# A change to a kernel

A Trainium2 kernel in Tile for eight cores. Each change is traced through the code before it is run; then its result is given, and at the end why.

## The inputs

From the reference program:

~~~python
D_MODEL = 1024
BATCH = 1
SEQ = 2048
DEPTH = 1
MIX_WIDTH = D_MODEL
GLA_WIDTH = MIX_WIDTH // 2
GMLP_WIDTH = MIX_WIDTH - GLA_WIDTH
GLA_HEADS = 4
GLA_DV = GLA_WIDTH // GLA_HEADS
GLA_DK = GLA_DV // 2
GLA_KEY_WIDTH = GLA_HEADS * GLA_DK
GLA_LOWRANK = 16
GLA_TAU = 16.0
GLA_CHUNK = 64
GMLP_GROUPS = 4
GMLP_GROUP_DIM = GMLP_WIDTH // GMLP_GROUPS
GMLP_CHUNK = 128
D_FF = int(math.ceil(8 * D_MODEL / 3 / 256) * 256)
EPS = 1e-6
PROJ_SIZES = [GLA_KEY_WIDTH, GLA_KEY_WIDTH, GLA_WIDTH, GLA_WIDTH,
              GLA_LOWRANK, GLA_LOWRANK, 2 * GMLP_WIDTH]
PROJ_WIDTH = sum(PROJ_SIZES)
PROJ_SPLITS = [int(v) for v in np.cumsum(PROJ_SIZES)[:-1]]
kernel_name = "hybrid_gla_gmlp_encoder_block"
_first_inputs = setup_float32
_narrow_inputs = setup_float32
~~~

The reference program's inputs, by name, type and shape, before any split over the cores:

~~~text
x: bfloat16 [1, 2048, 1024]
norm1_g: bfloat16 [1, 1024]
w_in: bfloat16 [1, 1024, 2592]
w_decay_f: bfloat16 [1, 16, 256]
b_decay_f: bfloat16 [1, 256]
w_decay_b: bfloat16 [1, 16, 256]
b_decay_b: bfloat16 [1, 256]
gla_norm_g: bfloat16 [1, 512]
gmlp_ln_g: bfloat16 [1, 512]
gmlp_ln_b: bfloat16 [1, 512]
w_spatial: bfloat16 [1, 4, 128, 128]
b_spatial: bfloat16 [1, 4, 128]
w_out: bfloat16 [1, 1024, 1024]
norm2_g: bfloat16 [1, 1024]
w_gate: bfloat16 [1, 1024, 2816]
w_up: bfloat16 [1, 1024, 2816]
w_down: bfloat16 [1, 2816, 1024]
final_norm_g: bfloat16 [1024]
~~~

## The kernel

This version passes the check below. Parts that the changes do not touch are left out, as marked.

~~~python
import numpy as np
import ml_dtypes
from contextlib import ExitStack
from concourse import bass, mybir
from concourse.libnrt import (
    PhysicalAddress,
    get_dma_mask_from_physical,
    logical_to_physical_core_id,
)
BF = mybir.dt.bfloat16
F32 = mybir.dt.float32
U16 = mybir.dt.uint16
ACT = mybir.ActivationFunctionType
ALU = mybir.AluOpType
ENG = mybir.EngineType
EPS = 1e-6
NW = 18
def input_shard_spec():
    return {"x": (None, ("core_a", "core_b", "hbm"), None)}
def _core_tables():
    m = np.ones((8, 2, 8, 8), np.float32)
    v = np.zeros((8, 2, 8), np.float32)
    for r in range(8):
        for j in range(8):
            v[r, 0, j] = j < r
            v[r, 1, j] = j > r
            for i in range(8):
                m[r, 0, j, i] = not j < i < r
                m[r, 1, j, i] = not r < i < j
    return np.concatenate([m.reshape(8, 128), v.reshape(8, 16)], axis=1)
def _constants():
    s = np.arange(128)[:, None]
    t = np.arange(128)[None, :]
# ... lines 34 to 38 left out
    ex = np.zeros((128, 2, 2, 8))
    cm = [(s[:, 0] <= 63) * 1.0, (s[:, 0] >= 64) * 1.0]
    for d in range(2):
        near, far = (0, 1) if d == 0 else (1, 0)
# ... lines 43 to 52 left out
def kernel(tc, ins, outs):
# ... lines 54 to 56 left out
    sy, act, dve, pe, pool = nc.sync, nc.scalar, nc.vector, nc.tensor, nc.gpsimd
# ... lines 58 to 61 left out
    with ExitStack() as es:
        es.enter_context(tc.manual_schedule(engines={ENG.PE, ENG.Activation, ENG.DVE, ENG.Pool, ENG.SP}))
        cst = es.enter_context(tc.sbuf_pool(name="cst", bufs=1))
# ... lines 65 to 68 left out
        ga = ga_cm.__enter__()
        ps = es.enter_context(tc.psum_pool(name="ps", bufs=6))
        psh = es.enter_context(tc.psum_pool(name="psh", bufs=2))
        def P(shape=(128, 512), dtype=F32, hold=False):
            pl = psh if hold else ps
            return pl.tile(list(shape), dtype, name="hold" if hold else "mm")
        xs = wk.tile([128, 2, 1024], BF, name="xs")
        warm = cst.tile([128, 512], BF, name="warm")
        dve.memset(warm[:], 0.0)
        cb = cst.tile([128, 544], BF, name="cb")
        gv_rows = cst.tile([24, 128], BF, name="gv_rows")
        wdec = cst.tile([97, 512], BF, name="wdec")
        dve.memset(wdec[:], 0.0)
        ident = cst.tile([128, 128], BF, name="ident")
# ... lines 83 to 89 left out
        w_in = ins["w_in"][0]
        def follow(ld, after):
            if after is not None:
                tc.add_manual_dep(ld.ins, after.ins.name, mybir.DependencyInfo(
                    mybir.DependencyClass.Sync, mybir.DependencyReason.DATA), reason="exchange first")
        def load_cols(w, c0, after=None):
            t = wp.tile([128, 8, 256], BF, name="w")
            follow(sy.dma_start(
                out=t[:], in_=w[:, c0 : c0 + 256].rearrange("(k p) n -> p k n", p=128)
            ), after)
            return t
        def load_wide(w, k0, c0, nk=4, nn=512, after=None):
            t = wp.tile([128, nk, nn], BF, name="w")
            follow(sy.dma_start(
                out=t[:],
                in_=w[k0 * 128 : (k0 + nk) * 128, c0 : c0 + nn].rearrange("(k p) n -> p k n", p=128),
            ), after)
            return t
        wv = []
        wlr = cst.tile([128, 8, 32], BF, name="wlr")
        for h in range(2):
            t = wp.tile([128, 4, 512], BF, name="w")
            wv.append(t)
            for k2 in range(2):
                r0 = 512 * h + 256 * k2
                sy.dma_start(out=t[:, 2 * k2 : 2 * k2 + 2, :],
                             in_=w_in[r0 : r0 + 256, 512:1024].rearrange("(k p) n -> p k n", p=128))
                if h == 0 and k2 == 0:
                    sy.dma_start(out=wlr[:], in_=w_in[:, 1536:1568].rearrange("(k p) n -> p k n", p=128))
        sy.dma_start(out=cb[:], in_=consts[:, :])
        wkk = load_cols(w_in, 256)
        wq = load_cols(w_in, 0)
        wsp = cst.tile([128, 4, 128], BF, name="wsp")
        bsp = cst.tile([128, 512], BF, name="bsp")
        lnb = cst.tile([128, 512], BF, name="lnb")
        sy.dma_start(out=wsp[:], in_=ins["w_spatial"][0].rearrange("g i j -> i g j"))
        sy.dma_start(out=lnb[:], in_=ins["gmlp_ln_b"][:, :].to_broadcast([128, 512]))
        sy.dma_start(out=bsp[:], in_=ins["b_spatial"][:, :, :].rearrange("l g i -> l (g i)").to_broadcast([128, 512]))
        pool.dma_start(out=wdec[0:16, 0:256], in_=ins["w_decay_f"][0])
        pool.dma_start(out=wdec[16:32, 256:512], in_=ins["w_decay_b"][0])
        pool.dma_start(out=wdec[96:97, 0:256], in_=ins["b_decay_f"][:, :])
        pool.dma_start(out=wdec[96:97, 256:512], in_=ins["b_decay_b"][:, :])
        ex0 = ga.tile([128, 8], U16, name="ex0")
        ev0 = ga.tile([128, 8, 8], U16, name="ev0")
        ex = ga.tile([128, 512], U16, name="ex")
        ev = ga.tile([128, 8, 512], U16, name="ev")
        cx = ExitStack()
        cc = cx.enter_context(tc.collective(replica_groups=groups, sems=2, shared_outs=[ev0[:], ev[:]]))
        pool.dma_start(out=gv_rows[8:16, :], in_=ins["norm2_g"][:, :].rearrange("l (k p) -> (l k) p", p=128))
        pool.dma_start(out=gv_rows[16:20, :], in_=ins["gla_norm_g"][:, :].rearrange("l (k p) -> (l k) p", p=128))
        pool.dma_start(out=gv_rows[20:24, :], in_=ins["gmlp_ln_g"][:, :].rearrange("l (k p) -> (l k) p", p=128))
        tab = cst.tile([128, 144], F32, name="tab")
        pool.dma_start(out=tab[:], in_=table[bass.ds(pid, 1), :].to_broadcast([128, 144]))
        wgv = [load_wide(w_in, 4 * h, 2080) for h in range(2)]
        wgu = [load_cols(w_in, 1568 + 256 * h) for h in range(2)]
        dmat = [cb[:, 0:128], cb[:, 128:256]]
        msk = cb[:, 256:512].rearrange("p (d t) -> p d t", d=2)
        excol = cb[:, 512:544].rearrange("p (n d c) -> p n d c", n=2, d=2)
        onesb = cst.tile([128, 128], BF, name="onesb")
        dve.memset(onesb[:], 1.0)
        epst = cst.tile([128, 1], F32, name="epst")
        dve.memset(epst[:], EPS)
        lnq = cst.tile([128, 1], F32, name="lnq")
        dve.memset(lnq[:], float(np.log(0.125)))
        sameb = {}
        for u in (64, 32):
            sameb[u] = cst.tile([128, u], BF, name=f"same{u}")
        same = cst.tile([128, 4, 32], F32, name="same")
        mh = cst.tile([128, 1], F32, name="mh")
        dve.memset(mh[:], -0.5)
        mark = cst.tile([1, 1], F32, name="mark")
        lrT = cst.tile([97, 256], BF, name="lrT")
        dve.memset(lrT[96:97, :], 1.0)
        def same_tokens():
            for u in (64, 32):
                dve.tensor_copy(sameb[u][:], ident[:, 0:u])
                for b in range(1, 128 // u):
                    dve.tensor_add(sameb[u][:], sameb[u][:], ident[:, b * u : (b + 1) * u])
            dve.tensor_copy(same[:], sameb[32][:].rearrange("p (o t) -> p o t", o=1).to_broadcast([128, 4, 32]))
        wps = P()
        def spin(n):
            for _ in range(n):
                pe.matmul(wps[:], warm[:, 0:128], warm[:], start=True, stop=True)
        spin(5)
        junk = wk.tile([128, 1024], BF, name="junk")
        lo, hi = slice(0, 512), slice(512, 1024)
        def sumsq_act(dst, src, cs):
            act.activation(junk[:, cs], src, ACT.Square, accum_out=dst)
        rs1 = wk.tile([128, 2], F32, name="rs1")
        dg1 = wk.tile([128, 2, 128], BF, name="dg1")
# ... lines 180 to 182 left out
        g1 = cst.tile([128, 8], F32, name="g1")
        dve.tensor_copy(g1[:], g1_ps[:])
        hT = ga.tile([128, 8, 256], BF, name="hT")
        xT = wk.tile([128, 8, 256], BF, name="xT")
        tps = {}
        for t in range(2):
            ts = slice(t * 128, (t + 1) * 128)
            for half in range(2):
                pt = tps[t, half] = P((128, 4, 128))
                for kk in range(4):
                    k = 4 * half + kk
                    pe.matmul(pt[:, kk, :], xs[:, t, k * 128 : (k + 1) * 128], ident[:], start=True, stop=True)
                if (t, half) != (0, 1):
                    ks = slice(4 * half, 4 * half + 4)
                    dve.tensor_tensor(hT[:, ks, ts], pt[:],
                                      g1[:, ks].rearrange("p (k o) -> p k o", o=1).to_broadcast([128, 4, 128]), ALU.mult)
                else:
                    for kk in range(4):
                        act.mul(hT[:, 4 + kk, ts], pt[:, kk, :], g1[:, 4 + kk : 5 + kk])
        sumsq_act(rs1[:, 1:2], xs[:, 1, :], slice(0, 1024))
        act.activation(rs1[:], rs1[:], ACT.Ln, bias=epst[:], scale=1.0 / 1024)
        act.activation(rs1[:], rs1[:], ACT.Exp, scale=-0.5)
        dve.tensor_copy(xT[:, 0:4, 0:128], tps[0, 0][:])
        for t in range(2):
            dve.tensor_scalar(dg1[:, t, :], ident[:], rs1[:, t : t + 1], None, ALU.mult)
        dve.tensor_copy(xT[:, 0:4, 128:256], tps[1, 0][:])
        for t in range(2):
            act.copy(xT[:, 4:8, t * 128 : (t + 1) * 128], tps[t, 1][:])
        for g in range(1, 3):
            act.copy(wdec[32 * g : 32 * g + 32, :], wdec[0:32, :])
        def fm(pt, w, h, src=None):
            src = hN if src is None else src
            for k in range(8):
                pe.matmul(pt[:, h, :], w[:, k, h * 128 : (h + 1) * 128], src[:, k, :],
                          start=k == 0, stop=k == 7)
        def tm(w2, t, pt, ks=range(8), src=None):
            src = hN if src is None else src
            for k in ks:
                pe.matmul(pt[:], src[:, k, t * 128 : (t + 1) * 128], w2[k // 4][:, k % 4, :],
                          start=k == 0, stop=k == 7)
            return pt
        v_ps = [P(hold=True) for _ in range(2)]
        for t in range(2):
            tm(wv, t, v_ps[t], range(2), hT)
        lr_ps = P((96, 256))
        for k in range(8):
            pe.matmul(lr_ps[32 * (k % 3) : 32 * (k % 3) + 32, :], wlr[:, k, :], hT[:, k, :], start=k < 3, stop=k >= 5)
        for t in range(2):
            tm(wv, t, v_ps[t], range(2, 4), hT)
        rr = wk.tile([128, 256], BF, name="rr")
        r_ps = P((128, 256))
        for t in range(2):
            pe.matmul(r_ps[:, t * 128 : (t + 1) * 128], onesb[:], dg1[:, t, :], start=True, stop=True)
        dve.tensor_copy(rr[:], r_ps[:])
        dve.tensor_tensor(lrT[0:96, :], lr_ps[:], rr[0:96, :], ALU.mult)
        hN = ga.tile([128, 8, 256], BF, name="hN")
        for k in range(0, 8, 4):
            dve.tensor_tensor(hN[:, k : k + 4, :], hT[:, k : k + 4, :],
                              rr[:].rearrange("p (o t) -> p o t", o=1).to_broadcast([128, 4, 256]), ALU.mult)
        rr2 = rr[:].rearrange("p (o t) -> p o t", o=1).to_broadcast([128, 2, 256])
        tm(wv, 0, v_ps[0], range(4, 8), hT)
        tm(wv, 1, v_ps[1], range(4, 6), hT)
        z_ps = []
        for n in range(2):
            zt = P()
            pe.matmul(zt[:], lrT[:, n * 128 : (n + 1) * 128], wdec[:], start=True, stop=True)
            z_ps.append(zt)
        tm(wv, 1, v_ps[1], range(6, 8), hT)
        k_ps = P((128, 2, 256))
        for h in range(2):
            fm(k_ps, wkk, h, hT)
        q_ps = P((128, 2, 256))
        fm(q_ps, wq, 0)
        wspT = cst.tile([128, 4, 128], BF, name="wspT")
        wspT_ps = P((128, 4, 128), BF)
        for g in range(4):
            pe.transpose(wspT_ps[:, g, :], wsp[:, g, :], ident[:])
        fm(q_ps, wq, 1)
        kr = ga.tile([128, 2, 256], BF, name="kr")
        qr = ga.tile([128, 2, 256], BF, name="qr")
        ab = ga.tile([128, 2, 512], F32, name="ab")
        la = ga.tile([128, 2, 512], BF, name="la")
        for n in range(2):
            act.activation(ab[:, n, :], z_ps[n][:], ACT.Abs)
        for n in range(2):
            act.activation(ab[:, n, :], ab[:, n, :], ACT.Exp, scale=-1.0)
        for n in range(2):
            act.activation(ab[:, n, :], ab[:, n, :], ACT.Ln, bias=1.0)
            dve.scalar_tensor_tensor(la[:, n, :], z_ps[n][:], 0.0, ab[:, n, :], ALU.min, ALU.subtract)
        v_sb = ga.tile([128, 2, 512], BF, name="v_sb")
        for t in range(2):
            act.mul(v_sb[:, t, :], v_ps[t][:], rs1[:, t : t + 1])
        dve.tensor_tensor(kr[:], k_ps[:], rr2, ALU.mult)
        dve.tensor_copy(wspT[:], wspT_ps[:])
        dve.tensor_copy(qr[:], q_ps[:])
        xp_ps = P((128, 4, 8))
        cum = []
        for n in range(2):
            ct = P((128, 4, 128))
            for dp in range(4):
                pe.matmul(ct[:, dp, :], la[:, n, dp * 128 : (dp + 1) * 128], dmat[dp // 2], start=True, stop=True)
            cum.append(ct)
        for dp in range(4):
            for n in range(2):
                pe.matmul(xp_ps[:, dp, 0:6], la[:, n, dp * 128 : (dp + 1) * 128], excol[:, n, dp // 2, 0:6],
                          start=n == 0, stop=n == 1)
        e1 = ga.tile([128, 2, 512], BF, name="e1")
        e2 = ga.tile([128, 2, 512], BF, name="e2")
        ea = ga.tile([128, 4, 6], F32, name="ea")
        kt = ga.tile([128, 2, 4, 128], BF, name="kt")
        qt = ga.tile([128, 2, 4, 128], BF, name="qt")
        def both_dirs(p, n):
            return p[:, :, n * 128 : (n + 1) * 128].rearrange("p (o r) t -> p o r t", o=1).to_broadcast([128, 2, 2, 128])
        def four(a):
            return a.rearrange("p (d r t) -> p d r t", d=2, r=2)
        for n in range(2):
            act.activation(e2[:, n, :], cum[n][:].rearrange("p a t -> p (a t)"), ACT.Exp, scale=-1.0 / 16)
            if n == 0:
                act.activation(ea[:], xp_ps[:, :, 0:6], ACT.Exp, scale=1.0 / 16)
                dve.tensor_copy(ex0[:].bitcast(F32), ea[:, :, 5:6].rearrange("p a o -> p (a o)"))
                inc0 = cc.remote_dma_broadcast_einops(ev0[:], ex0[:], remote_sem=cc.sems[0], repeat="R p f -> S p R f")
                cc.wait_inc(cc.sems[0], inc0, acquire=[ev0[:]])
                whg = [load_cols(w_in, 1024, after=pool.memset(mark[:], 0.0))]
        for n in range(2):
            dve.tensor_tensor(kt[:, n].rearrange("p (d r) t -> p d r t", d=2), both_dirs(kr, n),
                              four(e2[:, n, :]), ALU.mult)
        for n in range(2):
            act.activation(e1[:, n, :], cum[n][:].rearrange("p a t -> p (a t)"), ACT.Exp, bias=lnq[:],
                           scale=1.0 / 16)
        gv_ps = [P()]
        tm(wgv, 0, gv_ps[0], range(4))
        gvt = cst.tile([128, 24], F32, name="gvt")
        glah = cst.tile([128, 4], F32, name="glah")
        qg = cst.tile([128, 4, 128], F32, name="qg")
        q_g = P((128, 4, 128))
        for g in range(4):
            pe.matmul(q_g[:, g, :], lnb[:, g * 128 : (g + 1) * 128], wspT[:, g, :], start=True, stop=True)
        dve.tensor_tensor(qg[:].rearrange("p g i -> p (g i)"), q_g[:].rearrange("p g i -> p (g i)"), bsp[:], ALU.add)
        tm(wgv, 0, gv_ps[0], range(4, 8))
        kct = ga.tile([128, 2, 4, 128], BF, name="kct")
        for n in range(2):
            kp = P((128, 4, 128), BF)
            for dp in range(4):
                pe.transpose(kp[:, dp, :], kt[:, n, dp, :], ident[:])
            dve.tensor_copy(kct[:, n], kp[:])
        act.preload_act_table_set("gelu_and_others")
        vn = ga.tile([128, 2, 512], BF, name="vn")
        z = [rot.tile([128, 512], F32, name="zg") for _ in range(2)]
        ba = [rot.tile([128, 2], F32, name="ba") for _ in range(2)]
        rv = [rot.tile([128, 1], F32, name="rv") for _ in range(2)]
        def gate_stats(t):
            act.activation(z[t][:], gv_ps[t][:], ACT.Gelu)
        def gate_moments(t):
            bs = rot.tile([128, 6], F32, name="bs")
            dve.bn_stats(bs[:], z[t][:])
            dve.bn_aggr(ba[t][:], bs[:])
            pool.tensor_scalar(rv[t][:], ba[t][:, 1:2], EPS, None, ALU.add)
            pool.tensor_tensor(rv[t][:], rv[t][:], mh[:], ALU.pow)
        def gate_norm(t):
            dve.tensor_scalar(vn[:, t, :], z[t][:], ba[t][:, 0:1], rv[t][:], ALU.subtract, ALU.mult)
        for n in range(2):
            dve.tensor_tensor(qt[:, n].rearrange("p (d r) t -> p d r t", d=2), both_dirs(qr, n),
                              four(e1[:, n, :]), ALU.mult)
        gate_stats(0)
        gv_ps.append(P())
        tm(wgv, 1, gv_ps[1], range(2))
        st = []
        for n in range(2):
            s_ = P((128, 4, 128), hold=True)
            for dp in range(4):
                for hp in range(2):
                    h = 2 * (dp % 2) + hp
                    pe.matmul(s_[hp * 64 : hp * 64 + 64, dp, :], kct[:, n, dp, hp * 64 : hp * 64 + 64],
                              v_sb[:, n, h * 128 : (h + 1) * 128], start=True, stop=True)
            st.append(s_)
        tm(wgv, 1, gv_ps[1], range(2, 8))
        sx = ga.tile([128, 4, 128], BF, name="sx")
        s0 = ga.tile([128, 4, 128], F32, name="s0")
        e3 = ex[:].bitcast(BF).rearrange("p (a v) -> p a v", v=128)
        for dp in range(4):
            act.mul(s0[:, dp, :], st[0][:, dp, :], ea[:, dp, 2:3])
            dve.scalar_tensor_tensor(e3[:, dp, :], st[1][:, dp, :], ea[:, dp, 3:4], s0[:, dp, :], ALU.mult, ALU.add)
        gvt_ps = P((128, 24), BF)
        pe.transpose(gvt_ps[:], gv_rows[:], ident[0:24, 0:24])
        act.copy(gvt[:], gvt_ps[:])
        act.mul(glah[:], gvt[:, 16:20], 0.5)
        inc1 = cc.remote_dma_broadcast_einops(ev[:], ex[:], remote_sem=cc.sems[1], repeat="R p f -> S p R f")
        sent = pool.memset(mark[:], 0.0)
        qn = ga.tile([128, 4, 128], BF, name="qn")
        for dp in range(4):
            near = dp // 2
            pool.tensor_scalar(qn[:, dp, :], qt[:, near, dp, :], ea[:, dp, near : near + 1], None, ALU.mult)
        w_out = ins["w_out"][0]
        whg.append(load_cols(w_in, 1280, after=sent))
        wo = {}
        for c in (2, 3, 0, 1):
            wo[c] = load_wide(w_out, 2 * c, 0, nk=2, nn=1024, after=sent)
        evb = ev0[:].bitcast(F32)
        wt = ga.tile([128, 4, 8, 8], F32, name="wt")
        wj = ga.tile([128, 4, 8], F32, name="wj")
        dgj = ga.tile([128, 1, 8, 128], BF, name="dgj")
        for dp in range(4):
            d = dp // 2
            dve.tensor_tensor(
                wt[:, dp, :, :],
                evb[:, :, dp : dp + 1].rearrange("p i o -> p o i").to_broadcast([128, 8, 8]),
                tab[:, d * 64 : (d + 1) * 64].rearrange("p (j i) -> p j i", i=8), ALU.max)
        for w in (4, 2, 1):
            dve.tensor_tensor(wt[:, :, :, 0:w], wt[:, :, :, 0:w], wt[:, :, :, w : 2 * w], ALU.mult)
        for d in range(2):
            dve.tensor_tensor(wj[:, 2 * d : 2 * d + 2, :], wt[:, 2 * d : 2 * d + 2, :, 0],
                              tab[:, 128 + 8 * d : 136 + 8 * d].rearrange("p (o j) -> p o j", o=1).to_broadcast([128, 2, 8]),
                              ALU.mult)
        gate_stats(1)
        for t in range(2):
            gate_moments(t)
        for dp in range(4):
            act.mul(sx[:, dp, :], st[dp // 2][:, dp, :], ea[:, dp, 4:5])
        def diag_act(dp, js=range(1, 8)):
            for j in js:
                act.mul(dgj[:, 0, j, :], ident[:], wj[:, dp, j : j + 1])
        sin = ga.tile([128, 4, 128], BF, name="sin")
        tmp2 = ga.tile([128, 7, 128], BF, name="tmp2")
        def weigh_act(dp, js):
            for j in js:
                act.mul(tmp2[:, j - 1, :], ev[:, j, dp * 128 : (dp + 1) * 128].bitcast(BF), wj[:, dp, j : j + 1])
        def add_dve(dp):
            a = ga.tile([128, 3, 128], BF, name="a")
            dve.tensor_tensor(a[:], tmp2[:, 0:3, :], tmp2[:, 3:6, :], ALU.add)
            dve.tensor_tensor(a[:, 0, :], a[:, 0, :], a[:, 1, :], ALU.add)
            dve.tensor_tensor(a[:, 2, :], a[:, 2, :], tmp2[:, 6, :], ALU.add)
            dve.tensor_tensor(sin[:, dp, :], a[:, 0, :], a[:, 2, :], ALU.add)
        tmp = ga.tile([128, 7, 128], F32, name="tmp")
        def fold_pool(dp):
            pool.tensor_tensor(tmp[:], ev[:, 0:7, dp * 128 : (dp + 1) * 128].bitcast(BF),
                               wj[:, dp, 0:7].rearrange("p (j o) -> p j o", o=1).to_broadcast([128, 7, 128]), ALU.mult)
            pool.tensor_tensor(tmp[:, 0:3, :], tmp[:, 0:3, :], tmp[:, 3:6, :], ALU.add)
            for j in (1, 2):
                pool.tensor_tensor(tmp[:, 0, :], tmp[:, 0, :], tmp[:, j, :], ALU.add)
            pool.tensor_tensor(sin[:, dp, :], tmp[:, 0, :], tmp[:, 6, :], ALU.add)
        diag_act(3)
        cc.wait_inc(cc.sems[1], inc1, acquire=[ev[:]])
        cx.close()
        weigh_act(2, range(1, 4))
        for dp in range(2):
            fold_pool(dp)
        pr = {}
        for n in range(2):
            scs = [P((128, 2, 2, 128)) for _ in range(2)]
            for d in range(2):
                for r in range(2):
                    for hp in range(2):
                        pp = slice(hp * 64, hp * 64 + 64)
                        dp = 2 * d + r
                        pe.matmul(scs[hp][:, d, r, :], kt[pp, n, dp, :], qt[pp, n, dp, :], start=True, stop=True)
            for hp in range(2):
                p2 = rot.tile([128, 2, 2, 128], BF, name="p2")
                dve.tensor_tensor(p2[:], scs[hp][:],
                                  msk.rearrange("p d (o t) -> p d o t", o=1).to_broadcast([128, 2, 2, 128]), ALU.mult)
                p_ = ga.tile([128, 2, 128], BF, name=f"pr{n}{hp}")
                dve.tensor_tensor(p_[:], p2[:, 0], p2[:, 1], ALU.add)
                pr[n, hp] = p_
            if n == 0:
                gate_norm(0)
            else:
                gate_norm(1)
        uT = ga.tile([128, 4, 256], BF, name="uT")
        u_ps = [P((128, 2, 256)) for _ in range(2)]
        for h in range(2):
            for i in range(2):
                fm(u_ps[h], wgu[h], i)
        weigh_act(2, range(4, 8))
        add_dve(2)
        for h in range(2):
            act.activation(uT[:, 2 * h : 2 * h + 2, :], u_ps[h][:], ACT.Gelu)
        sg = ga.tile([128, 4, 256], BF, name="sg")
        sgh = ga.tile([128, 4, 256], BF, name="sgh")
        yT = wk.tile([128, 8, 256], BF, name="yT")
        def spatial():
            sps = [P((128, 2, 2, 128)) for _ in range(2)]
            for g in range(4):
                for t in range(2):
                    pe.matmul(sps[g // 2][:, g % 2, t, :], vn[:, t, g * 128 : (g + 1) * 128], wspT[:, g, :],
                              start=True, stop=True)
            sbs = []
            for g in range(5):
                if g < 4:
                    sb = rot.tile([128, 2, 128], BF, name="sb")
                    dve.scalar_tensor_tensor(sb[:], sps[g // 2][:, g % 2], gvt[:, 20 + g : 21 + g],
                                             qg[:, g : g + 1, :].to_broadcast([128, 2, 128]), ALU.mult, ALU.add)
                    sbs.append(sb)
                if g > 0:
                    dve.tensor_tensor(yT[:, 3 + g, :], sbs[g - 1][:].rearrange("p t i -> p (t i)"),
                                      uT[:, g - 1, :], ALU.mult)
        hg_ps = []
        for h in range(2):
            pt = P((128, 2, 256))
            for i in range(2):
                fm(pt, whg[h], i)
            if h == 0:
                spatial()
            th = rot.tile([128, 2, 256], F32, name="th")
            act.activation(th[:], pt[:], ACT.Tanh, scale=0.5)
            for r in range(2):
                gh = glah[:, 2 * h + r : 2 * h + r + 1]
                act.activation(sgh[:, 2 * h + r, :], th[:, r, :], ACT.Identity, bias=gh, scale=gh)
            hg_ps.append(pt)
        wg = ins["w_gate"][0]
        wu = ins["w_up"][0]
        wd = ins["w_down"][0]
        oT = [P((128, 2, 256), hold=True) for _ in range(2)]
        for h in range(4):
            o = oT[h % 2][:, h // 2, :]
            vs = slice(h * 128, (h + 1) * 128)
            for n in range(2):
                pe.matmul(o[:, n * 128 : (n + 1) * 128], v_sb[:, n, vs], pr[n, h % 2][:, h // 2, :],
                          start=(h < 2 and n == 0), stop=False)
        wo_ps = {}
        def wout(b, ks):
            if b not in wo_ps:
                wo_ps[b] = P((128, 2, 256))
            for ff in range(2):
                f = 2 * b + ff
                for k in ks:
                    pe.matmul(wo_ps[b][:, ff, :], wo[k // 2][:, k % 2, f * 128 : (f + 1) * 128], yT[:, k, :],
                              start=(k == 4 and ff == 0), stop=(k == 3 and ff == 1))
        y_b = (4, 5, 6, 7)
        sin_ps = P((128, 128))
        for j in range(1, 8):
            pe.matmul(sin_ps[:], dgj[:, 0, j, :], ev[:, j, 384:512].bitcast(BF), start=j == 1, stop=j == 7)
        act.copy(sin[:, 3, :], sin_ps[:])
        snf = ga.tile([128, 4, 128], BF, name="snf")
        for dp in (2, 0, 3, 1):
            far = 1 - dp // 2
            dve.scalar_tensor_tensor(snf[:, dp, :], sin_ps[:] if dp == 3 else sin[:, dp, :], ea[:, dp, far : far + 1],
                                     sx[:, dp, :], ALU.mult, ALU.add)
        dve.tensor_tensor(sg[:, 0:2, :], sgh[:, 0:2, :], hg_ps[0][:], ALU.mult)
        act.preload_act_table_set("natural_log_exp_and_others")
        dve.tensor_tensor(sg[:, 2:4, :], sgh[:, 2:4, :], pt[:], ALU.mult)
        wout(0, y_b)
        for dp, n in ((2, 1), (0, 0), (3, 1), (2, 0), (0, 1), (3, 0), (1, 0), (1, 1)):
            for hp in range(2):
                pp = slice(hp * 64, hp * 64 + 64)
                lhs, rhs = (sin, qn[pp, dp, :]) if n == dp // 2 else (snf, qt[pp, n, dp, :])
                pe.matmul(oT[hp][:, dp % 2, n * 128 : (n + 1) * 128], lhs[pp, dp, :], rhs,
                          start=False, stop=(dp, n) == (1, 1))
        wout(1, y_b)
        osq = ga.tile([128, 2, 512], BF, name="osq")
        rb = ga.tile([128, 2, 512], F32, name="rb")
        rbb = ga.tile([128, 2, 512], BF, name="rbb")
        on = ga.tile([128, 2, 512], BF, name="on")
        for i in range(2):
            act.activation(osq[:, i, :], oT[i][:].rearrange("p r t -> p (r t)"), ACT.Square)
            dve.tensor_tensor(on[:, i, :].rearrange("p (r t) -> p r t", r=2), oT[i][:], sg[:, i:4:2, :], ALU.mult)
        for i in range(2):
            sp = P()
            pe.matmul(sp[:], onesb[:], osq[:, i, :], start=True, stop=True)
            wout(2 + i, y_b)
            act.activation(rb[:, i, :], sp[:], ACT.Ln, bias=epst[:], scale=1.0 / 128)
# ... lines 542 to 544 left out
        x2T = wk.tile([128, 8, 256], BF, name="x2T")
        h2T = wk.tile([128, 8, 256], BF, name="h2T")
        xsq = xs[:].rearrange("p a (b c) -> p (a b) c", c=256)
        rr_2 = wk.tile([128, 256], F32, name="rr_2")
        def residual(b):
            fs = slice(2 * b, 2 * b + 2)
            dve.tensor_tensor(x2T[:, fs, :], wo_ps[b][:], xT[:, fs, :], ALU.add)
            for f in (2 * b, 2 * b + 1):
                dve.tensor_scalar(h2T[:, f, :], x2T[:, f, :], gvt[:, 8 + f : 9 + f], None, ALU.mult)
            act.activation(xsq[:, fs, :], x2T[:, fs, :], ACT.Square)
# ... lines 555 to 564 left out
        rcv = [fb.tile([128, 8, 1024 * u // 128], BF, name=f"rcv{i}") for i, (_, u) in enumerate(units)]
        cc = es.enter_context(
            tc.collective(replica_groups=groups, sems=len(units), shared_outs=[r_[:] for r_ in rcv])
        )
        aT = fb.tile([128, 22, 256], BF, name="aT")
        def gate_up(cg, cu, h, pt, ks=range(8)):
            for i, w in enumerate((cg, cu)):
                for k in ks:
                    pe.matmul(pt[:, i, :], w[:, k, h * 128 : (h + 1) * 128], h2T[:, k, :],
                              start=(k == 0 and i == 0), stop=(k == 7 and i == 1))
            return pt
        def swiglu(pt, m):
            sgl = rot.tile([128, 2, 256], F32, name="sgl")
            dve.tensor_tensor(sgl[:, 0, :], pt[:, 0, :], rr_2[:], ALU.mult)
            act.activation(sgl[:, 1, :], sgl[:, 0, :], ACT.Silu)
            dve.tensor_tensor(sgl[:, 1, :], sgl[:, 1, :], rr_2[:], ALU.mult)
            dve.tensor_tensor(aT[:, m, :], pt[:, 1, :], sgl[:, 1, :], ALU.mult)
# ... lines 582 to 611 left out
        for u in (64, 32):
            cw = 1024 * u // 128
            gains[u] = fb.tile([128, cw], BF, name=f"gain{u}")
# ... lines 615 to 617 left out
        act.preload_act_table_set("sqrt_and_others")
        def unit_mm(ui, ks):
            t0, u = units[ui]
            nq = 128 // u
# ... lines 622 to 636 left out
        un_ps = {}
        def early(ui):
            return 8 if units[ui][1] == 64 else 8
        for ui, (t0, u) in enumerate(units):
            nq = 128 // u
            cw = 1024 // nq
            x3 = fb.tile([128, cw], F32, name=f"x3{ui}")
            ss = fb.tile([128, 1], F32, name=f"ss{ui}")
            rs = fb.tile([128, 1], F32, name=f"rs{ui}")
# ... lines 646 to 648 left out
            if ui + 1 < len(units):
                hl = fb.tile([128, 2], BF, name=f"hl{ui}")
# ... lines 651 to 667 left out
            for arm in tc.SwitchCoreId([ENG.Pool, ENG.SP] + [], n=128):
                rank = arm.logical % 8
                if rank == 0:
                    lanes = 0
                    for r in range(1, 8):
                        sp_ = logical_to_physical_core_id(arm.logical + r, arm.node_id_4, trn_type="TRN2")
                        lanes += bin(get_dma_mask_from_physical(sp_, arm.pa.phys)).count("1")
                    cc.wait_entry_barrier(synchronizes=[rcv[ui][:]])
                    cc.wait_inc(cc.sems[ui], lanes, acquire=[rcv[ui][:]])
                    for q in range(nq):
                        eng = sy
# ... lines 679 to 686 left out
~~~

## The check

Each version is built for the chip and then run in the instruction-level simulator with its race detector on. The run must end, and the outputs must be finite and agree with the reference within bounds. A version can fail by a data race, a semaphore race, a deadlock, NaN or inf, wrong values, a read of memory that it has not written, or a refusal by the build. The simulator fills memory that was never written with NaN and refuses most reads of bytes that still belong to an earlier tile. Tile gives a tile its slot at its first write; tiles of one tag take their slots in the order in which the code first writes them, while other ready work may be reordered; a deadlock over slots is found when the kernel is built.

## Change 1, to the kernel above

~~~diff
--- before.py
+++ after.py
@@ -122,9 +122,6 @@
         wsp = cst.tile([128, 4, 128], BF, name="wsp")
         bsp = cst.tile([128, 512], BF, name="bsp")
         lnb = cst.tile([128, 512], BF, name="lnb")
-        sy.dma_start(out=wsp[:], in_=ins["w_spatial"][0].rearrange("g i j -> i g j"))
-        sy.dma_start(out=lnb[:], in_=ins["gmlp_ln_b"][:, :].to_broadcast([128, 512]))
-        sy.dma_start(out=bsp[:], in_=ins["b_spatial"][:, :, :].rearrange("l g i -> l (g i)").to_broadcast([128, 512]))
         pool.dma_start(out=wdec[0:16, 0:256], in_=ins["w_decay_f"][0])
         pool.dma_start(out=wdec[16:32, 256:512], in_=ins["w_decay_b"][0])
         pool.dma_start(out=wdec[96:97, 0:256], in_=ins["b_decay_f"][:, :])
@@ -141,7 +138,9 @@
         tab = cst.tile([128, 144], F32, name="tab")
         pool.dma_start(out=tab[:], in_=table[bass.ds(pid, 1), :].to_broadcast([128, 144]))
         wgv = [load_wide(w_in, 4 * h, 2080) for h in range(2)]
-        wgu = [load_cols(w_in, 1568 + 256 * h) for h in range(2)]
+        sy.dma_start(out=wsp[:], in_=ins["w_spatial"][0].rearrange("g i j -> i g j"))
+        sy.dma_start(out=lnb[:], in_=ins["gmlp_ln_b"][:, :].to_broadcast([128, 512]))
+        sy.dma_start(out=bsp[:], in_=ins["b_spatial"][:, :, :].rearrange("l g i -> l (g i)").to_broadcast([128, 512]))
         dmat = [cb[:, 0:128], cb[:, 128:256]]
         msk = cb[:, 256:512].rearrange("p (d t) -> p d t", d=2)
         excol = cb[:, 512:544].rearrange("p (n d c) -> p n d c", n=2, d=2)
@@ -210,9 +209,9 @@
             act.copy(xT[:, 4:8, t * 128 : (t + 1) * 128], tps[t, 1][:])
         for g in range(1, 3):
             act.copy(wdec[32 * g : 32 * g + 32, :], wdec[0:32, :])
-        def fm(pt, w, h, src=None):
+        def fm(pt, w, h, src=None, ks=range(8)):
             src = hN if src is None else src
-            for k in range(8):
+            for k in ks:
                 pe.matmul(pt[:, h, :], w[:, k, h * 128 : (h + 1) * 128], src[:, k, :],
                           start=k == 0, stop=k == 7)
         def tm(w2, t, pt, ks=range(8), src=None):
@@ -253,11 +252,6 @@
             fm(k_ps, wkk, h, hT)
         q_ps = P((128, 2, 256))
         fm(q_ps, wq, 0)
-        wspT = cst.tile([128, 4, 128], BF, name="wspT")
-        wspT_ps = P((128, 4, 128), BF)
-        for g in range(4):
-            pe.transpose(wspT_ps[:, g, :], wsp[:, g, :], ident[:])
-        fm(q_ps, wq, 1)
         kr = ga.tile([128, 2, 256], BF, name="kr")
         qr = ga.tile([128, 2, 256], BF, name="qr")
         ab = ga.tile([128, 2, 512], F32, name="ab")
@@ -269,63 +263,94 @@
         for n in range(2):
             act.activation(ab[:, n, :], ab[:, n, :], ACT.Ln, bias=1.0)
             dve.scalar_tensor_tensor(la[:, n, :], z_ps[n][:], 0.0, ab[:, n, :], ALU.min, ALU.subtract)
-        v_sb = ga.tile([128, 2, 512], BF, name="v_sb")
-        for t in range(2):
-            act.mul(v_sb[:, t, :], v_ps[t][:], rs1[:, t : t + 1])
         dve.tensor_tensor(kr[:], k_ps[:], rr2, ALU.mult)
-        dve.tensor_copy(wspT[:], wspT_ps[:])
-        dve.tensor_copy(qr[:], q_ps[:])
         xp_ps = P((128, 4, 8))
-        cum = []
-        for n in range(2):
-            ct = P((128, 4, 128))
+        cum = [P((128, 4, 128)) for _ in range(2)]
+        for n in range(2):
             for dp in range(4):
-                pe.matmul(ct[:, dp, :], la[:, n, dp * 128 : (dp + 1) * 128], dmat[dp // 2], start=True, stop=True)
-            cum.append(ct)
+                pe.matmul(cum[n][:, dp, :], la[:, n, dp * 128 : (dp + 1) * 128], dmat[dp // 2], start=True, stop=True)
+            if n == 0:
+                fm(q_ps, wq, 1, ks=range(4))
         for dp in range(4):
             for n in range(2):
                 pe.matmul(xp_ps[:, dp, 0:6], la[:, n, dp * 128 : (dp + 1) * 128], excol[:, n, dp // 2, 0:6],
                           start=n == 0, stop=n == 1)
+        fm(q_ps, wq, 1, ks=range(4, 8))
         e1 = ga.tile([128, 2, 512], BF, name="e1")
         e2 = ga.tile([128, 2, 512], BF, name="e2")
         ea = ga.tile([128, 4, 6], F32, name="ea")
         kt = ga.tile([128, 2, 4, 128], BF, name="kt")
         qt = ga.tile([128, 2, 4, 128], BF, name="qt")
+        kct = ga.tile([128, 2, 4, 128], BF, name="kct")
+        v_sb = ga.tile([128, 2, 512], BF, name="v_sb")
         def both_dirs(p, n):
             return p[:, :, n * 128 : (n + 1) * 128].rearrange("p (o r) t -> p o r t", o=1).to_broadcast([128, 2, 2, 128])
         def four(a):
             return a.rearrange("p (d r t) -> p d r t", d=2, r=2)
+        act.mul(v_sb[:, 0, :], v_ps[0][:], rs1[:, 0:1])
+        kp = [P((128, 4, 128), BF) for _ in range(2)]
         for n in range(2):
             act.activation(e2[:, n, :], cum[n][:].rearrange("p a t -> p (a t)"), ACT.Exp, scale=-1.0 / 16)
-            if n == 0:
-                act.activation(ea[:], xp_ps[:, :, 0:6], ACT.Exp, scale=1.0 / 16)
-                dve.tensor_copy(ex0[:].bitcast(F32), ea[:, :, 5:6].rearrange("p a o -> p (a o)"))
-                inc0 = cc.remote_dma_broadcast_einops(ev0[:], ex0[:], remote_sem=cc.sems[0], repeat="R p f -> S p R f")
-                cc.wait_inc(cc.sems[0], inc0, acquire=[ev0[:]])
-                whg = [load_cols(w_in, 1024, after=pool.memset(mark[:], 0.0))]
-        for n in range(2):
             dve.tensor_tensor(kt[:, n].rearrange("p (d r) t -> p d r t", d=2), both_dirs(kr, n),
                               four(e2[:, n, :]), ALU.mult)
+        act.activation(ea[:], xp_ps[:, :, 0:6], ACT.Exp, scale=1.0 / 16)
+        dve.tensor_copy(ex0[:].bitcast(F32), ea[:, :, 5:6].rearrange("p a o -> p (a o)"))
+        inc0 = cc.remote_dma_broadcast_einops(ev0[:], ex0[:], remote_sem=cc.sems[0], repeat="R p f -> S p R f")
+        cc.wait_inc(cc.sems[0], inc0, acquire=[ev0[:]])
+        sent0 = pool.memset(mark[:], 0.0)
+        wgu = [load_cols(w_in, 1568 + 256 * h, after=sent0) for h in range(2)]
+        act.mul(v_sb[:, 1, :], v_ps[1][:], rs1[:, 1:2])
         for n in range(2):
             act.activation(e1[:, n, :], cum[n][:].rearrange("p a t -> p (a t)"), ACT.Exp, bias=lnq[:],
                            scale=1.0 / 16)
+        dve.tensor_copy(qr[:], q_ps[:])
         gv_ps = [P()]
         tm(wgv, 0, gv_ps[0], range(4))
+        for n in range(2):
+            for dp in range(4):
+                pe.transpose(kp[n][:, dp, :], kt[:, n, dp, :], ident[:])
+            dve.tensor_copy(kct[:, n], kp[n][:])
+        tm(wgv, 0, gv_ps[0], range(4, 6))
+        for n in range(2):
+            dve.tensor_tensor(qt[:, n].rearrange("p (d r) t -> p d r t", d=2), both_dirs(qr, n),
+                              four(e1[:, n, :]), ALU.mult)
+        st = []
+        for n in range(2):
+            s_ = P((128, 4, 128), hold=True)
+            for dp in range(4):
+                for hp in range(2):
+                    h = 2 * (dp % 2) + hp
+                    pe.matmul(s_[hp * 64 : hp * 64 + 64, dp, :], kct[:, n, dp, hp * 64 : hp * 64 + 64],
+                              v_sb[:, n, h * 128 : (h + 1) * 128], start=True, stop=True)
+            st.append(s_)
+        tm(wgv, 0, gv_ps[0], range(6, 8))
         gvt = cst.tile([128, 24], F32, name="gvt")
         glah = cst.tile([128, 4], F32, name="glah")
         qg = cst.tile([128, 4, 128], F32, name="qg")
+        wspT = cst.tile([128, 4, 128], BF, name="wspT")
+        wspT_ps = P((128, 5, 128), BF)
+        pe.transpose(wspT_ps[:, 4, 0:24], gv_rows[:], ident[0:24, 0:24])
+        for g in range(4):
+            pe.transpose(wspT_ps[:, g, :], wsp[:, g, :], ident[:])
+        gv_ps.append(P())
+        tm(wgv, 1, gv_ps[1])
+        sx = ga.tile([128, 4, 128], BF, name="sx")
+        s0 = ga.tile([128, 4, 128], F32, name="s0")
+        e3 = ex[:].bitcast(BF).rearrange("p (a v) -> p a v", v=128)
+        for dp in range(4):
+            act.mul(s0[:, dp, :], st[0][:, dp, :], ea[:, dp, 2:3])
+            dve.scalar_tensor_tensor(e3[:, dp, :], st[1][:, dp, :], ea[:, dp, 3:4], s0[:, dp, :], ALU.mult, ALU.add)
+        inc1 = cc.remote_dma_broadcast_einops(ev[:], ex[:], remote_sem=cc.sems[1], repeat="R p f -> S p R f")
+        sent = pool.memset(mark[:], 0.0)
+        act.preload_act_table_set("gelu_and_others")
+        dve.tensor_copy(wspT[:], wspT_ps[:, 0:4, :])
         q_g = P((128, 4, 128))
         for g in range(4):
             pe.matmul(q_g[:, g, :], lnb[:, g * 128 : (g + 1) * 128], wspT[:, g, :], start=True, stop=True)
-        dve.tensor_tensor(qg[:].rearrange("p g i -> p (g i)"), q_g[:].rearrange("p g i -> p (g i)"), bsp[:], ALU.add)
-        tm(wgv, 0, gv_ps[0], range(4, 8))
-        kct = ga.tile([128, 2, 4, 128], BF, name="kct")
-        for n in range(2):
-            kp = P((128, 4, 128), BF)
-            for dp in range(4):
-                pe.transpose(kp[:, dp, :], kt[:, n, dp, :], ident[:])
-            dve.tensor_copy(kct[:, n], kp[:])
-        act.preload_act_table_set("gelu_and_others")
+        qn = ga.tile([128, 4, 128], BF, name="qn")
+        for dp in range(4):
+            near = dp // 2
+            pool.tensor_scalar(qn[:, dp, :], qt[:, near, dp, :], ea[:, dp, near : near + 1], None, ALU.mult)
         vn = ga.tile([128, 2, 512], BF, name="vn")
         z = [rot.tile([128, 512], F32, name="zg") for _ in range(2)]
         ba = [rot.tile([128, 2], F32, name="ba") for _ in range(2)]
@@ -340,47 +365,14 @@
             pool.tensor_tensor(rv[t][:], rv[t][:], mh[:], ALU.pow)
         def gate_norm(t):
             dve.tensor_scalar(vn[:, t, :], z[t][:], ba[t][:, 0:1], rv[t][:], ALU.subtract, ALU.mult)
-        for n in range(2):
-            dve.tensor_tensor(qt[:, n].rearrange("p (d r) t -> p d r t", d=2), both_dirs(qr, n),
-                              four(e1[:, n, :]), ALU.mult)
-        gate_stats(0)
-        gv_ps.append(P())
-        tm(wgv, 1, gv_ps[1], range(2))
-        st = []
-        for n in range(2):
-            s_ = P((128, 4, 128), hold=True)
-            for dp in range(4):
-                for hp in range(2):
-                    h = 2 * (dp % 2) + hp
-                    pe.matmul(s_[hp * 64 : hp * 64 + 64, dp, :], kct[:, n, dp, hp * 64 : hp * 64 + 64],
-                              v_sb[:, n, h * 128 : (h + 1) * 128], start=True, stop=True)
-            st.append(s_)
-        tm(wgv, 1, gv_ps[1], range(2, 8))
-        sx = ga.tile([128, 4, 128], BF, name="sx")
-        s0 = ga.tile([128, 4, 128], F32, name="s0")
-        e3 = ex[:].bitcast(BF).rearrange("p (a v) -> p a v", v=128)
-        for dp in range(4):
-            act.mul(s0[:, dp, :], st[0][:, dp, :], ea[:, dp, 2:3])
-            dve.scalar_tensor_tensor(e3[:, dp, :], st[1][:, dp, :], ea[:, dp, 3:4], s0[:, dp, :], ALU.mult, ALU.add)
-        gvt_ps = P((128, 24), BF)
-        pe.transpose(gvt_ps[:], gv_rows[:], ident[0:24, 0:24])
-        act.copy(gvt[:], gvt_ps[:])
-        act.mul(glah[:], gvt[:, 16:20], 0.5)
-        inc1 = cc.remote_dma_broadcast_einops(ev[:], ex[:], remote_sem=cc.sems[1], repeat="R p f -> S p R f")
-        sent = pool.memset(mark[:], 0.0)
-        qn = ga.tile([128, 4, 128], BF, name="qn")
-        for dp in range(4):
-            near = dp // 2
-            pool.tensor_scalar(qn[:, dp, :], qt[:, near, dp, :], ea[:, dp, near : near + 1], None, ALU.mult)
         w_out = ins["w_out"][0]
-        whg.append(load_cols(w_in, 1280, after=sent))
+        whg = [load_cols(w_in, 1024 + 256 * h, after=sent) for h in range(2)]
         wo = {}
         for c in (2, 3, 0, 1):
             wo[c] = load_wide(w_out, 2 * c, 0, nk=2, nn=1024, after=sent)
         evb = ev0[:].bitcast(F32)
         wt = ga.tile([128, 4, 8, 8], F32, name="wt")
         wj = ga.tile([128, 4, 8], F32, name="wj")
-        dgj = ga.tile([128, 1, 8, 128], BF, name="dgj")
         for dp in range(4):
             d = dp // 2
             dve.tensor_tensor(
@@ -393,24 +385,25 @@
             dve.tensor_tensor(wj[:, 2 * d : 2 * d + 2, :], wt[:, 2 * d : 2 * d + 2, :, 0],
                               tab[:, 128 + 8 * d : 136 + 8 * d].rearrange("p (o j) -> p o j", o=1).to_broadcast([128, 2, 8]),
                               ALU.mult)
-        gate_stats(1)
+        for t in range(2):
+            gate_stats(t)
+        dve.tensor_tensor(qg[:].rearrange("p g i -> p (g i)"), q_g[:].rearrange("p g i -> p (g i)"), bsp[:], ALU.add)
         for t in range(2):
             gate_moments(t)
+        act.copy(gvt[:], wspT_ps[:, 4, 0:24])
+        act.mul(glah[:], gvt[:, 16:20], 0.5)
         for dp in range(4):
             act.mul(sx[:, dp, :], st[dp // 2][:, dp, :], ea[:, dp, 4:5])
-        def diag_act(dp, js=range(1, 8)):
-            for j in js:
-                act.mul(dgj[:, 0, j, :], ident[:], wj[:, dp, j : j + 1])
         sin = ga.tile([128, 4, 128], BF, name="sin")
-        tmp2 = ga.tile([128, 7, 128], BF, name="tmp2")
-        def weigh_act(dp, js):
-            for j in js:
-                act.mul(tmp2[:, j - 1, :], ev[:, j, dp * 128 : (dp + 1) * 128].bitcast(BF), wj[:, dp, j : j + 1])
+        tmp2 = ga.tile([128, 2, 7, 128], BF, name="tmp2")
+        def weigh_act(dp):
+            for j in range(1, 8):
+                act.mul(tmp2[:, dp - 2, j - 1, :], ev[:, j, dp * 128 : (dp + 1) * 128].bitcast(BF), wj[:, dp, j : j + 1])
         def add_dve(dp):
             a = ga.tile([128, 3, 128], BF, name="a")
-            dve.tensor_tensor(a[:], tmp2[:, 0:3, :], tmp2[:, 3:6, :], ALU.add)
+            dve.tensor_tensor(a[:], tmp2[:, dp - 2, 0:3, :], tmp2[:, dp - 2, 3:6, :], ALU.add)
             dve.tensor_tensor(a[:, 0, :], a[:, 0, :], a[:, 1, :], ALU.add)
-            dve.tensor_tensor(a[:, 2, :], a[:, 2, :], tmp2[:, 6, :], ALU.add)
+            dve.tensor_tensor(a[:, 2, :], a[:, 2, :], tmp2[:, dp - 2, 6, :], ALU.add)
             dve.tensor_tensor(sin[:, dp, :], a[:, 0, :], a[:, 2, :], ALU.add)
         tmp = ga.tile([128, 7, 128], F32, name="tmp")
         def fold_pool(dp):
@@ -420,10 +413,9 @@
             for j in (1, 2):
                 pool.tensor_tensor(tmp[:, 0, :], tmp[:, 0, :], tmp[:, j, :], ALU.add)
             pool.tensor_tensor(sin[:, dp, :], tmp[:, 0, :], tmp[:, 6, :], ALU.add)
-        diag_act(3)
         cc.wait_inc(cc.sems[1], inc1, acquire=[ev[:]])
         cx.close()
-        weigh_act(2, range(1, 4))
+        weigh_act(2)
         for dp in range(2):
             fold_pool(dp)
         pr = {}
@@ -451,10 +443,10 @@
         for h in range(2):
             for i in range(2):
                 fm(u_ps[h], wgu[h], i)
-        weigh_act(2, range(4, 8))
-        add_dve(2)
         for h in range(2):
             act.activation(uT[:, 2 * h : 2 * h + 2, :], u_ps[h][:], ACT.Gelu)
+        add_dve(2)
+        weigh_act(3)
         sg = ga.tile([128, 4, 256], BF, name="sg")
         sgh = ga.tile([128, 4, 256], BF, name="sgh")
         yT = wk.tile([128, 8, 256], BF, name="yT")
@@ -507,14 +499,11 @@
                     pe.matmul(wo_ps[b][:, ff, :], wo[k // 2][:, k % 2, f * 128 : (f + 1) * 128], yT[:, k, :],
                               start=(k == 4 and ff == 0), stop=(k == 3 and ff == 1))
         y_b = (4, 5, 6, 7)
-        sin_ps = P((128, 128))
-        for j in range(1, 8):
-            pe.matmul(sin_ps[:], dgj[:, 0, j, :], ev[:, j, 384:512].bitcast(BF), start=j == 1, stop=j == 7)
-        act.copy(sin[:, 3, :], sin_ps[:])
+        add_dve(3)
         snf = ga.tile([128, 4, 128], BF, name="snf")
         for dp in (2, 0, 3, 1):
             far = 1 - dp // 2
-            dve.scalar_tensor_tensor(snf[:, dp, :], sin_ps[:] if dp == 3 else sin[:, dp, :], ea[:, dp, far : far + 1],
+            dve.scalar_tensor_tensor(snf[:, dp, :], sin[:, dp, :], ea[:, dp, far : far + 1],
                                      sx[:, dp, :], ALU.mult, ALU.add)
         dve.tensor_tensor(sg[:, 0:2, :], sgh[:, 0:2, :], hg_ps[0][:], ALU.mult)
         act.preload_act_table_set("natural_log_exp_and_others")
~~~

### Trace

1. The hunks in order.
 - Loads of `wsp`, `lnb` and `bsp` on SP move after the `wgv` loads. The two `wgu` loads leave that place.
 - `fm` gains `ks`.
 - The `wspT` block leaves the q projection, and `fm(q_ps, wq, 1)` is split into k 0..3 and 4..7 around `cum`.
 - The middle is reordered: `v_sb`, `e2`, `kt`, first exchange, `e1`, `qr`, `kp`/`kct`, `qt`, `st`. `wgu` now follows `sent0`.
 - `wspT_ps` becomes `(128, 5, 128)` BF and also takes the `gv_rows` transpose; `gvt_ps` goes. The second send precedes `q_g`.
 - Both `whg` loads follow `sent`. `dgj`, `diag_act` and `sin_ps` go.
 - `tmp2` becomes `[128, 2, 7, 128]`; dp 3 uses `weigh_act(3)` and `add_dve(3)`; `snf` reads `sin` for every dp.

2. SP and tag "w". Could the later `wgu` disturb the weight slots? First writes before: wv(2), wkk, wq, wgv(2), wgu(2), whg0, whg1, wo(4). After: the same order, 14 tiles. Only the waits differ. `load_cols(w_in, 1568 + 256 * h, after=sent0)` waits for a Pool memset that follows `cc.wait_inc(cc.sems[0], inc0, ...)`. That wait needs every core's `ex0`, which needs xs, wlr, cb, wdec and earlier data, all issued ahead of `wgu`. First PE use of `wgu` is `fm(u_ps[h], wgu[h], i)`, long after. No cycle passes through SP.

3. Moved constants. `wsp` is first read at `pe.transpose(wspT_ps[:, g, :], wsp[:, g, :], ident[:])`, `lnb` at `q_g`, `bsp` at the `qg` add. The three `sy.dma_start` lines precede all of these, and Tile puts the waits on the reads.

4. q accumulation. `fm(q_ps, wq, 1, ks=range(4))` gives start at k=0; the second call gives stop at k=7, with start false at k=4. Between them lie matmuls into `cum[1]` and `xp_ps`, other banks. The start at h=1 clears the bank's bits (the Trainium skill, PSUM page: the whole 2 KiB bank, bits and not data). Is half h=0 still accumulating? `fm(q_ps, wq, 0)` ran its k=7 earlier, so its data stand. `qr` is copied after k=7.

5. Slots of tag "mm", six of them, by first write: lr, r, z0, z1, k, q, cum0, cum1, xp, gv0, kp0, kp1, wspT, gv1, q_g, then scs.
 - cum0 and cum1 can take the slots of lr and r, released by the `lrT` product and the `rr` copy. xp takes z0's, released by `la[0]`; gv0 takes z1's; kp0 takes k's, released by `kr`.
 - At kp1 the six may hold q, cum0, cum1, xp, gv0, kp0. Releases available: `ea` for xp, `e1` for cum, `qr` for q. All stand earlier in the code than the transposes. The list `kp = [P(...)]` made earlier holds nothing until its first write.
 - wspT, gv1 and q_g then take three more; gv0 is still live, so four are held.
 - scs: before its first write the code has `gate_stats` of both t, `gvt`, `wspT` and the `qg` add, so all four are releasable. Does any release wait on PE work behind scs? ACT up to `sx` needs `st`, gv1 and `wspT_ps`, all earlier on PE; DVE up to `gate_moments` needs q_g, also earlier.

6. Tag "hold", two slots: v0, v1, st0, st1, oT0, oT1. st0 needs `act.mul(v_sb[:, 0, :]...)`, st1 needs the t=1 product. Both stand on ACT ahead of `e1`. `s0`, the first ACT step that waits for `st`, comes after `e1`. oT waits for the `e3` and `sx` reads, all earlier. The chain runs one way.

7. Cycle test across the reordered engines.
 - DVE: `kr`, kt0, kt1, `ex0`, `qr`, kct0, kct1, `qt`, four `e3`, `wspT`, `wt`/`wj`, `qg`, moments.
 - PE: cum0, q part, cum1, xp, q rest, gv0 part, kp0, kp1, gv0 part, st, gv0 rest, wspT, gv1, q_g.
 - ACT: v_sb0, e2 twice, `ea`, v_sb1, e1 twice, `s0`, gelu.
 - kct needs kp, which needs kt; st needs kct and `v_sb`; `e3` needs st and `s0`; q_g needs the `wspT` copy, which stands behind `e3`. PE does st before q_g, so `e3` never waits for q_g.
 - Pool: inc0, wait, `sent0`, inc1 (needs `e3`), `sent`, `qn`, moments, wait on sems[1]. `gate_norm(0)` needs `rv`, ahead of that last wait.
 - Between cores each sends inc1 before it waits for sems[1]. Every edge points backwards in its queue.

8. Shared bank in `wspT_ps`. Size is 5·128·2 = 1280 bytes, inside 2048. Five 2-byte transposes write disjoint pieces; 24 and 128 columns are even, and the starts 1024, 0, 256, 512 and 768 bytes are word aligned, so each pair fills one word, which is what the PSUM page asks for. They overwrite and never add. The open question is two readers: DVE copies `wspT_ps[:, 0:4, :]` and ACT copies `wspT_ps[:, 4, 0:24]`. The Trainium skill's PSUM page names even read against read on one bank and quadrant a collision. Tile orders any two engines on one bank within a tensor, and both reads are of one tile. The ACT copy is written later in the code and waits for the DVE copy, whose predecessors do not include it. Columns 24..127 of row 4 are never written, and no line reads them.

9. `gvt` and `glah` move later. First readers: `glah` in `sgh`, `gvt` 20..23 in `spatial()`, 8..15 in `residual`. All follow the `act.copy`. Written on ACT; the DVE readers get a dependency. `gv_rows` has its DMAs far earlier; rows 0..7 are loaded in left-out lines.

10. Exchange buffers. `ex0` is written by DVE from `ea[:, :, 5:6]`; `ea` now comes after both `e2`, with no change of data. xp is complete for all dp. sems[0] and sems[1] each keep one send and one wait. `mark` gets two Pool memsets as it did, and nothing reads it. `ev` is read after `cc.wait_inc(cc.sems[1], inc1, acquire=[ev[:]])`, and `weigh_act(3)` is further on still.

11. dp 3 by hand. `weigh_act(3)` writes `tmp2[:, 1, j-1, :]` for j = 1, 4, 7 at indices 0, 3, 6; all seven are written. `add_dve(3)`: a0=t0+t3, a1=t1+t4, a2=t2+t5, a0+=a1, a2+=t6, sin=a0+a2, so seven terms once each. Is j=0 missing? `v[r, 1, j] = j > r` is zero at j=0, so it contributes nothing. Before, the diagonal matmuls ran j 1..7 over the same terms. Sums now round to BF, the same arithmetic that dp 2 used. `weigh_act(2)` writes half 0, so the dp 3 products do not overwrite what `add_dve(2)` reads. The second `a` reuses its tag after the first's DVE reads, on the same engine. `snf` and the matmuls read `sin[:, 3, :]` after that; `lhs` takes `sin` for dp 3, n=1.

12. Space: `tmp2` grows by 1792 bytes per partition and `dgj` frees 2048. Other SBUF tiles keep their sizes. Pool gets no PSUM operand: `qn` reads `qt` and `ea`, both in SBUF.

13. Weighing. The riskiest new access is the pair of reads of one PSUM bank by DVE and ACT, closed by Tile's per-bank ordering inside one tile. Next is the kp1 slot, closed by `ea`, `e1` and `qr` standing earlier. The arithmetic is the same apart from BF rounding on dp 3. The forecast is a pass, with residual doubt over the left-out lines and the BF tolerance.

Verdict before the run: it passes the check (chance of passing: 90 in 100).

### Result

The version passed the check.

## Why change 1 passed

A near version read memory that it had not written, or went out of bounds:

~~~text
concourse.bass_interp.WorkerFailure: Worker process crashed during simulation: 1 (exit code 1), 2 (exit code 1), 3 (exit code 1), 4 (exit code 1), 5 (exit code 1), 6 (exit code 1), 7 (exit code 1), 8 (exit code 1)
Worker 1 raised RuntimeError: Attempt to read data for sbuf tensor wspT_415 (id: 60) accessed memory that's uninitialized
(The other workers' errors are in this exception's `raised`, and on stderr.)
~~~

From that version to this one:

~~~diff
--- before.py
+++ after.py
@@ -335,7 +335,4 @@
         gv_ps.append(P())
         tm(wgv, 1, gv_ps[1])
-        q_g = P((128, 4, 128))
-        for g in range(4):
-            pe.matmul(q_g[:, g, :], lnb[:, g * 128 : (g + 1) * 128], wspT[:, g, :], start=True, stop=True)
         sx = ga.tile([128, 4, 128], BF, name="sx")
         s0 = ga.tile([128, 4, 128], F32, name="s0")
@@ -348,4 +345,7 @@
         act.preload_act_table_set("gelu_and_others")
         dve.tensor_copy(wspT[:], wspT_ps[:, 0:4, :])
+        q_g = P((128, 4, 128))
+        for g in range(4):
+            pe.matmul(q_g[:, g, :], lnb[:, g * 128 : (g + 1) * 128], wspT[:, g, :], start=True, stop=True)
         qn = ga.tile([128, 4, 128], BF, name="qn")
         for dp in range(4):
~~~

The change moves the `wspT` block late, and the easiest thing to break was a read of `wspT` placed ahead of its only writer. `dve.tensor_copy(wspT[:], wspT_ps[:, 0:4, :])` is that writer. It stands after the four `e3` products and the second send.

In this version the `q_g` matmuls, which take `wspT[:, g, :]` as an operand, come after that copy in the code. Tile therefore sees a write and then a read, and orders PE behind DVE. The transposes that feed the copy stand earlier still, right before `gv_ps.append(P())`.

The near version differs only in where those matmuls stand: directly after `tm(wgv, 1, gv_ps[1])`, ahead of the copy. At that point nothing has written `wspT`, so there is no earlier write for a dependency to attach to. Its message names the tensor, `wspT_415`, as uninitialized. The rule comes from the message and the Tile notes: dependencies follow the order in which accesses are traced, so a read ahead of its writer gets no wait.

The other moved users hold too: `spatial()` reads `wspT` later, and `gvt` and `glah` are written before `sgh`, `spatial()` and `residual`.

The trace in hindsight. Step 7 decided it, with "q_g needs the `wspT` copy", which is the order that the near version breaks; the last step ranked the shared bank higher. Step 7's "Pool: inc0, wait, `sent0`" and step 2's "a Pool memset that follows `cc.wait_inc`" treat the wait as holding Pool. It only declares a count; readers of `ev0` and `ev` wait, so `sent0` waits for no peer through it. Step 7's "wait on sems[1]" at the end of the Pool queue has the same fault: nothing on Pool stops there, and `fold_pool` waits only because it reads `ev`. Step 5's sequence has `wspT_ps` in its place, and its releases stand. Step 11's half-buffer count (seven terms, j=0 zero) holds for the tables printed. The result settles the doubts over slots and BF rounding in the simulator; step 8's two-reader question on a chip is not run.

To carry over. When a block that fills a tile is moved later, check that every reader of that tile stands after the new place of the write in code order, since Tile can only order a read behind a write it has already traced.
